# A change to a kernel

A Trainium2 kernel in raw Bass. Each change is traced through the code before it is run; then its result is given, and at the end why.

## The inputs

From the reference program:

~~~python
D_MODEL = 1024
BATCH = 1
SEQ = 256
DEPTH = 2
N_MIXERS = 2
N_ATTN_LAYERS = (DEPTH + 1) // 2
N_SGU_LAYERS = DEPTH // 2
N_HEADS = 16
N_KV_HEADS = 4
HEAD_DIM = 64
Q_PER_KV = N_HEADS // N_KV_HEADS
WINDOW = 128
BLOCK = 128
Q_DIM = N_HEADS * HEAD_DIM
KV_DIM = N_KV_HEADS * HEAD_DIM
QKV_DIM = Q_DIM + 2 * KV_DIM
ALIBI_MAX_BIAS = 8.0
CHUNK = 128
SGU_HALF = 3 * D_MODEL
N_SGU_GROUPS = 8
SGU_GROUP_DIM = SGU_HALF // N_SGU_GROUPS
D_FF = 2816
CONV_WIDTH = 3
EPS = 1e-6
DEPTH_2 = 1
D_SSM = D_MODEL
SSM_HEAD_DIM = 64
SSM_HEADS = D_SSM // SSM_HEAD_DIM
SSM_GROUPS = 2
SSM_STATE = 128
CONV_WIDTH_2 = 5
D_XBC = D_SSM + 2 * SSM_GROUPS * SSM_STATE
ATTN_HEAD_DIM = 64
ATTN_HEADS = D_MODEL // ATTN_HEAD_DIM
ATTN_KV_HEADS = 4
D_ATTN = ATTN_HEADS * ATTN_HEAD_DIM
D_KV = ATTN_KV_HEADS * ATTN_HEAD_DIM
D_MIX = D_SSM + D_ATTN
D_FF_2 = 4 * D_MODEL
IN_SIZES = (D_SSM, D_XBC, 2 * SSM_HEADS, D_ATTN, D_KV, D_KV)
D_IN = sum(IN_SIZES)
_drawn_inputs = setup_inputs
def setup_inputs(seed=0):
    out = dict(first_inputs(seed))
    for name, value in second_inputs(seed + 1).items():
        if name != "x":
            out[name + "_2"] = value
    return out
def setup_inputs(seed=0):
    import zlib
    import numpy as np
    out = dict(_drawn_inputs(seed))
    spreads = {}
    factors = {'sgu_ln_g': 3.365,
     'sgu_ln_b': 8.0,
     'ffn_conv_b': 3.192,
     'conv_b_2': 8.0,
     'd_skip_2': 5.5,
     'ssm_norm_2': 2.898,
     'attn_sink_2': 8.0,
     'norm_mlp_post_2': 3.059}
    for name, (base, spread) in spreads.items():
        noise = np.random.default_rng([zlib.crc32(name.encode()), seed]).standard_normal(out[name].shape)
        drawn = base * np.exp(spread * noise) if base else spread * noise
        out[name] = __import__('jax').numpy.asarray(drawn.astype(out[name].dtype))
    for name, factor in factors.items():
        out[name] = (out[name] * factor).astype(out[name].dtype)
    return out
~~~

## The kernel

This version passes the check below. Parts that the changes do not touch are left out, as marked.

~~~python
import math
from collections import namedtuple
import concourse.bass as bass
import numpy as np
from concourse import mybir
F32 = mybir.dt.float32
F32R = mybir.dt.float32r
ACT = mybir.ActivationFunctionType
ALU = mybir.AluOpType
AX = mybir.AxisListType
P = 128
SEQ = 256
TT = SEQ // P
D = 1024
KT = D // P
EPS = 1e-6
HEADS, KV_HEADS, DH = 16, 4, 64
REP = HEADS // KV_HEADS
QT = HEADS * DH // P
KVT = KV_HEADS * DH // P
QKT = QT + KVT
QK_ORDER = [t for g in range(KVT) for t in (QT + g, *range(REP * g, REP * g + REP))]
HEAD_AT = [REP * (2 * (t // REP) + half) + t % REP for t in range(QT) for half in range(2)]
SLOPE = [2.0 ** (-8.0 * (h + 1) / HEADS) for h in HEAD_AT]
FT = 2816 // P
SG = 3072
SGT = SG // P
SGC = SG // 512
GROUPS = 8
XT = 1536 // P
MT = 4096 // P
RING = 6
WARM_FIRST, WARM = 2, 4
HELD = 4
UNIT = 1024
# ... lines 36 to 38 left out
N_SGV = N_FFN0 + 3 * FT
N_SGU = N_SGV + 4 * SGC
N_SGO = N_SGU + SGT
N_FFN1 = N_SGO + SGT
N_MIX = N_FFN1 + 3 * FT
N_Z = N_MIX + XT + QT + KVT + 2
N_WO2 = N_Z + KT
N_MLP = N_WO2 + 2 * KT
UNITS = N_MLP + 2 * MT
# ... lines 48 to 54 left out
M_SINK1, M_SINK2, M_BV, M_DTB, M_ALOG, M_SKIP, M_BS, MISC = np.cumsum(
# ... lines 56 to 59 left out
def build(nc, w, x_in, cols_in, misc_in, tables_in, rows_in, ws_in, wdt_in, out):
# ... lines 61 to 64 left out
    def signals(prefix, names):
        return namedtuple(prefix, names)(*(sem(f"{prefix}_{name}") for name in names.split()))
# ... lines 67 to 73 left out
    misc = sb("misc", [P, MISC])
    tab = sb("tab", [P, TABLES])
    row = sb("row", [P, 2, D])
# ... lines 77 to 79 left out
    st = sb("st", [P, 96])
    pad = sb("pad", [P, 2, SEQ + 4])
    arena = sb("arena", [P, 16640])
    ps = nc.alloc_psum_tensor("ps", [P, 8, 512], F32)
# ... lines 84 to 92 left out
    ident, le, gt, ge, lt, one = (tab[:, o:o + P] for o in (T_ID, T_LE, T_GT, T_GE, T_LT, T_ONE))
    ybuf = cut(0, TT, D)
# ... lines 95 to 98 left out
    unit_used = sem("unit_used")
# ... lines 100 to 116 left out
    def hi_to(act, n):
        while act_at[0] <= min(n, UNITS - 1):
            hi_of(act, act_at[0])
            act_at[0] += 1
    def lo_to(dve, n):
        while dve_at[0] <= min(n, UNITS - 1):
            lo_of(dve, dve_at[0])
            dve_at[0] += 1
# ... lines 125 to 128 left out
    def features(pe, n, o, i=0, pre=None):
        s = n % RING
        pe.wait_ge(lo_done, n + 1 + RING * i)
        for k in range(KT):
            if pre is not None:
                pe.wait_ge(pre.lo, pre.base + k + 1)
            c = slice(k * P, (k + 1) * P)
            mm = three(pe, o, w_hi[:, s, c], w_lo[:, s, c], a_hi[:, k, :], a_lo[:, k, :],
                       k == 0, k == KT - 1)
        mm.then_inc(unit_used, 1)
    def tokens(pe, n, o, k0, nk, width, i=0, pre=None, tiles=range(TT)):
        s = n % RING
        pe.wait_ge(lo_done, n + 1 + RING * i)
        for k in range(nk):
            if pre is not None:
                pe.wait_ge(pre.lo, pre.base + k0 + k + 1)
            c = slice(k * width, (k + 1) * width)
            for tt in tiles:
                t = slice(tt * P, (tt + 1) * P)
                mm = three(pe, o[tt], a_hi[:, k0 + k, t], a_lo[:, k0 + k, t],
                           w_hi[:, s, c], w_lo[:, s, c], k0 + k == 0, k0 + k == KT - 1)
        if tiles[-1] == TT - 1:
            mm.then_inc(unit_used, 1)
    def accumulate(pe, n, slot, first, last, i=0, tiles=range(TT)):
        s = n % RING
        if tiles[0] == 0:
            pe.wait_ge(lo_done, n + 1 + RING * i)
        for tt in tiles:
# ... lines 157 to 160 left out
                    mm = pe.matmul(ps[:, 2 * tt + c, :], a[:, slot, t],
                                   b[:, s, c * 512:(c + 1) * 512], start=f, stop=z)
        if tiles[-1] == TT - 1:
            mm.then_inc(unit_used, 1)
# ... lines 165 to 171 stand in the diff
    ROW = cut(16384, SEQ)
    EPS_COL = st[:, 90:91]
    def turn_pe(pe, q, base=4):
        for k in range(KT):
            if k % 4 == 0:
                pe.wait_ge(q.scaled, 2 * TT * q.n + TT * (k // 4 + 1))
            for tt in range(TT):
                mm = pe.transpose(turned(k, base)[:, tt * P:(tt + 1) * P], ybuf[:, tt, k * P:(k + 1) * P], ident)
            if k % 2:
                mm.then_inc(q.turned, 1)
    def keep_warm(pe, products, bank, *after):
        pe.wait_ge(*after)
        for _ in range(products):
            pe.matmul(ps[:, bank, 0:P], ident, ident, start=True, stop=True)
    def norm_squares(act, q, view, done, c0):
        for tt in range(TT):
            act.wait_ge(*done(tt))
            if tt:
                act.wait_ge(q.sum, TT * q.n + tt)
            act.activation(junk[:, :], view(tt), ACT.Square,
                           accum_out=st[:, c0 + tt:c0 + tt + 1]).then_inc(q.sum, 1)
    def norm_root(act, q, c0):
        act.wait_ge(q.mean, q.n + 1)
        act.activation(st[:, c0 + 4:c0 + 6], st[:, c0 + 2:c0 + 4], ACT.Sqrt).then_inc(q.root, 1)
# ... lines 196 to 198 left out
    def norm_mean(dve, q, c0):
        dve.wait_ge(q.sum, TT * (q.n + 1))
        dve.tensor_scalar(st[:, c0 + 2:c0 + 4], st[:, c0:c0 + 2], 1.0 / D, EPS,
                          ALU.mult, ALU.add).then_inc(q.mean, 1)
# ... lines 203 to 209 left out
    def scale_dve(dve, q, c0, src):
        for h in range(2):
            c = slice(h * D // 2, (h + 1) * D // 2)
            for tt in range(TT):
                dve.tensor_scalar(ybuf[:, tt, c], src[:, tt, c], st[:, c0 + 6 + tt:c0 + 7 + tt], None,
                                  ALU.mult).then_inc(q.scaled, 1)
    def turned(k, base=4):
# ... lines 217 to 219 left out
    def halves_act(act, q, g, base=4, tiles=range(KT)):
        for k in tiles:
            act.wait_ge(q.turned, KT // 2 * q.n + k // 2 + 1)
            act.activation(a_hi[:, k, :], turned(k, base), ACT.Copy, scale=gain(g, k)).then_inc(q.hi, 1)
    def halves_dve(dve, q, g, base=4):
        for k in range(KT):
            dve.wait_ge(q.hi, KT * q.n + k // 2 * 2 + 2)
            dve.scalar_tensor_tensor(a_lo[:, k, :], turned(k, base), gain(g, k),
                                     a_hi[:, k, :].bitcast(F32), ALU.mult,
                                     ALU.subtract).then_inc(q.lo, 1)
    def update(n, n_last):
        return Update(n, n_last, *post_sems, next_sems)
    acc = [ps[:, 2 * tt:2 * tt + 2, :].rearrange("p a b -> p (a b)") for tt in range(TT)]
    def acc_ready(eng, u, tt):
        if tt:
            eng.wait_ge(unit_used, u.n_last + 1)
        else:
            eng.wait_ge(u.tile0, u.n + 1)
    def after(u):
        return Pre(u.next.lo, 2 * KT * u.n + KT)
    def tile(tt):
        return slice(tt * P, (tt + 1) * P)
    def held_pe(pe, u, held, ready, first, turn_early):
        for n, slot in held:
            ready(slot)
            mm = accumulate(pe, n, slot, first and n == held[0][0], n == u.n_last, tiles=(0,))
        mm.then_inc(u.tile0, 1)
# ... lines 247 to 253 stand in the diff
        bank, c = (6, 7, 1, 2)[k // 2] if tt else 4 + k // 4, k % 2 if tt else k % 4
# ... lines 255 to 268 stand in the diff
            mm = pe.matmul(ps[:, bank, tile(tt)], st[:, 14 + tt:15 + tt].to_broadcast([P, P]), ident,
                           start=True, stop=True)
        mm.then_inc(u.next.row, 1)
    def row_dve(dve, rows, bank):
        dve.wait_ge(next_sems.row, rows)
        dve.tensor_copy(ROW, ps[:, bank, 0:SEQ]).then_inc(next_sems.row_out, 1)
        dve.wait_ge(next_sems.row_out, rows)
    def post_act(act, u, tt, bias):
        if bias:
            act.wait_ge(u.biased, tt + 1)
        else:
            acc_ready(act, u, tt)
        act.activation(junk[:, :], ybuf[:, tt, :] if bias else acc[tt], ACT.Square,
                       accum_out=st[:, tt:tt + 1]).then_inc(u.sum, 1)
        act.wait_ge(u.sum, TT * u.n + tt + 1)
        act.activation(st[:, 4 + tt:5 + tt], st[:, tt:tt + 1], ACT.Sqrt, bias=EPS_COL,
                       scale=1.0 / D).then_inc(u.root, 1)
    def next_act(act, u, tt):
        act.wait_ge(u.added, 4 * u.n + 2 * tt + 2)
        act.activation(junk[:, :], x[:, tt, :], ACT.Square,
                       accum_out=st[:, 8 + tt:9 + tt]).then_inc(u.next.sum, 1)
        act.wait_ge(u.next.sum, TT * u.n + tt + 1)
        act.activation(st[:, 12 + tt:13 + tt], st[:, 8 + tt:9 + tt], ACT.Sqrt, bias=EPS_COL,
                       scale=1.0 / D).then_inc(u.next.root, 1)
    def hi_tile_act(act, u, tt, g, tiles=range(KT)):
        for k in tiles:
            act.wait_ge(u.next.turned, KT * (TT * u.n + tt) + spun_with(tt, k))
            act.activation(a_hi[:, k, tile(tt)], spun(tt, k), ACT.Copy,
                           scale=gain(g, k)).then_inc(u.next.hi, 1)
    def lo_tile_dve(dve, u, tt, g):
        for k in range(KT):
            dve.wait_ge(u.next.hi, KT * (TT * u.n + tt) + spun_with(tt, k))
            dve.scalar_tensor_tensor(a_lo[:, k, tile(tt)], spun(tt, k), gain(g, k),
                                     a_hi[:, k, tile(tt)].bitcast(F32), ALU.mult,
                                     ALU.subtract).then_inc(u.next.lo, 1)
    def add_dve(dve, u, tt, r, bias):
        acc_ready(dve, u, tt)
        if tt == 0:
            dve.wait_ge(row_loaded[r % 2], 16 * (r // 2 + 1))
        if bias is not None:
            if tt == 0:
                dve.wait_ge(row_loaded[bias % 2], 16 * (bias // 2 + 1))
            dve.tensor_tensor(ybuf[:, tt, :], acc[tt], row[:, bias % 2, :], ALU.add).then_inc(u.biased, 1)
            dve.wait_ge(u.biased, tt + 1)
            term = cut(3072 + tt * D, D)
            for h in range(2):
                dve.tensor_tensor(term[:, half(h)], ybuf[:, tt, half(h)], row[:, r % 2, half(h)],
                                  ALU.mult).then_inc(u.term, 1)
            dve.wait_ge(u.term, 2 * tt + 2)
            dve.wait_ge(u.root, tt + 1)
            dve.reciprocal(st[:, 6 + tt:7 + tt], st[:, 4 + tt:5 + tt]).then_inc(u.inv, 1)
            dve.wait_ge(u.inv, tt + 1)
            for h in range(2):
                dve.scalar_tensor_tensor(x[:, tt, half(h)], term[:, half(h)], st[:, 6 + tt:7 + tt],
                                         x[:, tt, half(h)], ALU.mult, ALU.add).then_inc(u.added, 1)
            return
        dve.wait_ge(u.sum, TT * u.n + tt + 1)
        for h in range(2):
            dve.tensor_tensor(ybuf[:, tt, half(h)], acc[tt][:, half(h)], row[:, r % 2, half(h)],
                              ALU.mult).then_inc(u.term, 1)
            if h == 0:
                dve.wait_ge(u.root, TT * u.n + tt + 1)
                dve.reciprocal(st[:, 6 + tt:7 + tt], st[:, 4 + tt:5 + tt]).then_inc(u.inv, 1)
                dve.wait_ge(u.inv, TT * u.n + tt + 1)
            dve.wait_ge(u.term, 4 * u.n + 2 * tt + h + 1)
            dve.scalar_tensor_tensor(x[:, tt, half(h)], ybuf[:, tt, half(h)], st[:, 6 + tt:7 + tt],
                                     x[:, tt, half(h)], ALU.mult, ALU.add).then_inc(u.added, 1)
    def half(h):
        return slice(h * D // 2, (h + 1) * D // 2)
# ... lines 338 to 350 stand in the diff
        next_act(act, u, 0)
        if bias:
            post_act(act, u, 1, bias)
            hi_tile_act(act, u, 0, g)
        else:
            hi_tile_act(act, u, 0, g)
            post_act(act, u, 1, bias)
        hi_tile_act(act, u, 1, g)
        hi_to(act, u.n_last + 4)
        next_act(act, u, 1)
        act.preload_act_table(following)
        hi_to(act, u.n_last + RING)
    def update_dve(dve, u, g, r, bias=None):
        add_dve(dve, u, 0, r, bias)
        if bias is None:
            lo_tile_dve(dve, u, 0, g)
            add_dve(dve, u, 1, r, bias)
        else:
            add_dve(dve, u, 1, r, bias)
            lo_tile_dve(dve, u, 0, g)
        next_inverse(dve, u, 0)
# ... lines 372 to 396 stand in the diff
        for tt in range(TT):
            post_act(act, u, tt, False)
    def last_update_dve(dve, u, r):
        for tt in range(TT):
            add_dve(dve, u, tt, r, None)
    F_CV, F_GL, F_PR, F_GR = cut(3072, 2, SEQ), cut(3584, 2, SEQ), cut(4096, 2, SEQ), cut(4608, 2, SEQ)
    def ffn_sems(name):
        return signals(name, "copied conv gelu scaled product hi lo")
# ... lines 405 to 418 left out
    def ffn_pe(pe, f, n0, u, following, turn_early=True):
        for n in range(2):
            features(pe, n0 + n, ps[:, 3 * n, 0:SEQ], pre=after(u))
        row_pe(pe, u, 1)
        ffn_in_pe(pe, f, n0, 1)
        ffn_in_pe(pe, f, n0, 2)
        pe.wait_ge(next_sems.row_out, f_row[f])
        pe.wait_ge(f.lo, 1)
        accumulate(pe, f_out(n0, 0), f_slot(0), True, False)
        ffn_in_pe(pe, f, n0, 3)
        pe.wait_ge(f.lo, 2)
        accumulate(pe, f_out(n0, 1), f_slot(1), False, False)
        with pe.Fori(0, (FT - 6) // 2) as i:
            for t in (4, 5):
                ffn_in_pe(pe, f, n0, t, i)
                pe.wait_ge(f.lo, t - 1 + 2 * i)
                accumulate(pe, f_out(n0, t - 2), f_slot(t), False, False, i)
        ffn_in_pe(pe, f, n0, FT - 2)
        ffn_in_pe(pe, f, n0, FT - 1)
        held = [(f_out(n0, t), f_slot(t)) for t in range(FT - HELD, FT)]
        held_pe(pe, following, held, lambda slot: pe.wait_ge(f.lo, FT - HELD + [s for _, s in held].index(slot) + 1),
                False, turn_early)
# ... lines 441 to 510 left out
    A_Q, A_K, A_V = cut(3072, QT, SEQ), cut(5120, KVT, SEQ), cut(5632, TT, KV_HEADS * DH)
    def qk_bank(j):
        return 4 + j % 4 if j else 0
    def qk1_pe(pe, j, pre=None):
# ... lines 515 to 521 left out
    def qk1_dve(dve, j):
        dve.wait_ge(unit_used, N_QKV1 + j + 1)
        is_k, g = j % (1 + REP) == 0, j // (1 + REP)
        dst = A_K[:, g, :] if is_k else A_Q[:, j - 1 - g, :]
# ... lines 526 to 529 left out
        for tt in range(TT):
# ... lines 531 to 610 left out
    def attn_normalise(eng, q, first, g, b, done):
        seen, at, width = attn_plan(first)
        s = A_S[:, g % 3, :, at[b]:at[b] + P * len(seen[b])]
        inv = stq[:, g % 2, 6, b * REP:(b + 1) * REP].rearrange("p (r a) -> p r a", a=1)
# ... lines 615 to 619 left out
    def attn_dve(dve, q, first, m_sink):
        seen, at, width = attn_plan(first)
        dist = tab[:, T_D1:T_D1 + width] if first else tab[:, T_D2:T_D2 + width]
        def maxima(g):
# ... lines 624 to 641 left out
            two = lambda k: stat(k).rearrange("p (b r) -> p b r", b=TT)
# ... lines 643 to 740 left out
    G_V, G_U = cut(0, TT, SG), cut(TT * SG, SGT, SEQ)
# ... lines 742 to 744 left out
    L_SUM, L_SQ, L_TOT, L_NEG, L_VSUM, L_VAR, L_ROOT, L_INV, L_SHIFT = 0, 12, 24, 26, 28, 30, 32, 34, 36
    g_sem = signals("sgu", "v u u_scaled masked rows rows_out stat square root vn mixed affine gated product hi lo")
# ... lines 747 to 754 left out
    def sgu_spatial(pe, j, i=0):
# ... lines 756 to 761 left out
                G_WS[:, bass.ds(g + 2 * i, 1), :].rearrange("p a t -> p (a t)")
            mm = pe.matmul(ps[:, 4 + j % 3, c * P:(c + 1) * P], G_VN[:, j % 3, c, :], rhs,
                           start=True, stop=True)
# ... lines 765 to 771 stand in the diff
        pe.wait_ge(g_sem.masked, 1)
        for h in range(2):
            mm = pe.matmul(ps[:, 6 + h, :], one, G_WS[:, 4 * h:4 * h + 4, :], start=True, stop=True)
# ... lines 775 to 777 left out
        row_pe(pe, u, 6)
# ... lines 779 to 792 left out
        pe.wait_ge(next_sems.row_out, 2)
# ... lines 794 to 798 left out
        def out_tile(j, i=0):
            pe.wait_ge(g_sem.lo, j + 1 + 6 * i)
# ... lines 801 to 817 left out
    def sgu_act(act):
# ... lines 819 to 841 left out
        def pair(p, i, split):
            split(0)
            act.wait_ge(g_sem.u_scaled, p + 1 + 3 * i)
            dst = G_U[:, 2 * p:2 * p + 2, :] if isinstance(i, int) else G_U[:, bass.ds(2 * p + 6 * i, 2), :]
# ... lines 846 to 848 left out
        def vn(j, i=0):
            if j >= 3:
                act.wait_ge(g_sem.mixed, j - 2 + 6 * i)
            for tt in range(TT):
                src = G_V[:, tt, j * P:(j + 1) * P] if isinstance(i, int) else \
                    G_V[:, tt, bass.ds(j * P + 6 * P * i, P)]
                act.activation(G_VN[:, j % 3, tt, :], src, ACT.Identity,
                               bias=lns[:, L_SHIFT + tt:L_SHIFT + tt + 1],
                               scale=lns[:, L_INV + tt:L_INV + tt + 1]).then_inc(g_sem.vn, 1)
# ... lines 858 to 977 left out
    def sgu_pool(pool):
        def affine(j):
# ... lines 980 to 985 left out
            pool.tensor_tensor(G_AFF[:, b, :], G_AFF[:, b, :], misc[:, M_BS + g * P:M_BS + (g + 1) * P],
                               ALU.add).then_inc(g_sem.affine, 1)
# ... lines 988 to 991 left out
    S_X, S_B, S_F = cut(6144, TT, D), cut(8192, TT, 256), cut(8704, 4, SEQ)
    S_T, S_XDD, S_ST = cut(9728, 2, 512), cut(10752, 512), cut(11264, 2, 512)
    S_E, S_LA, S_CB = cut(12288, 4, 512), cut(14336, 2, 512), cut(15360, 2, 2, P)
    S_CV, S_SL = cut(12288, 2, SEQ), cut(12800, 2, SEQ)
    S_Z = cut(12288, TT, D)
    x_sem = signals("xbc", "copied conv silu turned moved")
# ... lines 998 to 1007 stand in the diff
                pe.wait_ge(x_sem.moved, j - 1)
            for tt in range(TT):
# ... lines 1010 to 1019 stand in the diff
                turn(j - 1)
# ... lines 1021 to 1033 stand in the diff
            dst = S_X[:, :, j * P:(j + 1) * P] if j < 8 else S_B[:, :, (j - 8) * P:(j - 7) * P]
            act.activation(dst, ps[:, 6 + j % 2, 0:SEQ].rearrange("p (a b) -> p a b", a=TT),
# ... lines 1036 to 1045 stand in the diff
            if j == DT_STEP:
                dt_act(act)
            if j == DT_SUMS + 1:
                decay_act(act)
            act.wait_ge(x_sem.conv, 5 * j + 5)
# ... lines 1051 to 1061 stand in the diff
            dve.tensor_scalar(S_CV[:, b, :], pad[:, b, 0:SEQ], cols[:, c:c + 1], cols[:, c + 5:c + 6],
                              ALU.mult, ALU.add).then_inc(x_sem.conv, 1)
            for k in range(1, 5):
                dve.wait_ge(x_sem.conv, 5 * j + k)
                dve.scalar_tensor_tensor(S_CV[:, b, :], pad[:, b, k:k + SEQ], cols[:, c + k:c + k + 1],
                                         S_CV[:, b, :], ALU.mult, ALU.add).then_inc(x_sem.conv, 1)
            lo_to(dve, x_unit(j) + 6)
            if j == DT_STEP:
                dt_dve(dve)
# ... lines 1071 to 1080 stand in the diff
    d_sem = signals("dt", "w_hi w_lo product step exp ln sums decay")
    V_A, V_NEG, V_E, V_U, V_L, V_D, V_EQ, V_D2, V_RD, V_T, V_DT, V_DA = range(12)
    def dt_pe(pe):
        pe.wait_ge(d_sem.w_lo, 1)
        for tt in range(TT):
            t = slice(tt * P, (tt + 1) * P)
            for k in range(KT):
                mm = three(pe, ps[:, 1, 32 * tt:32 * tt + 32], a_hi[:, k, t], a_lo[:, k, t],
# ... lines 1089 to 1105 stand in the diff
        act.activation(ex[:, :, :].rearrange("p a b -> p (a b)"), ps[:, 1, 128:192], ACT.Exp).then_inc(d_sem.decay, 1)
    def dt_dve(dve):
        v = lambda k: dts[:, k, :]
        two = lambda k: v(k).rearrange("p (a b) -> p a b", a=TT)
        row32 = lambda t, o: t[:, o:o + 32].rearrange("p (a b) -> p a b", a=1).to_broadcast([P, TT, 32])
        step = [0]
        def then(ins):
            ins.then_inc(d_sem.step, 1)
# ... lines 1114 to 1120 stand in the diff
        then(dve.tensor_scalar(v(V_D), v(V_U), 1.0, None, ALU.subtract))
        then(dve.tensor_scalar(v(V_EQ), v(V_U), 1.0, None, ALU.is_equal))
        then(dve.tensor_tensor(v(V_D2), v(V_D), v(V_EQ), ALU.add))
        then(dve.reciprocal(v(V_RD), v(V_D2)))
        then(dve.tensor_tensor(v(V_T), v(V_E), v(V_RD), ALU.mult))
        dve.wait_ge(d_sem.ln, 1)
        then(dve.tensor_tensor(v(V_D), v(V_L), v(V_EQ), ALU.add))
# ... lines 1128 to 1130 left out
    s_sem = signals("ssd", "la diff exp m pair cb cb_out decayed xdd state state_out off scaled skipped t y comb")
# ... lines 1132 to 1134 left out
    def eight(v):
        return v.rearrange("p (h e) -> p h e", h=8)
    def y_of(n):
        return ybuf[:, n % 2, (n // 2) * 512:(n // 2 + 1) * 512]
# ... lines 1139 to 1145 stand in the diff
            if b >= 2:
                pool.wait_ge(s_sem.diff, b - 1)
            o = 32 * c + 16 * d + 8 * g + 4 * q
            mask = (gt, lt)[d].rearrange("p (a b) -> p a b", a=1).to_broadcast([P, 4, P])
            pool.tensor_tensor(S_LA[:, b % 2, :].rearrange("p (h t) -> p h t", h=4), mask,
                               heads_bc(dts[:, V_DA, o:o + 4], 4, P), ALU.mult).then_inc(s_sem.la, 1)
            if b % 2 and 3 <= b <= 9:
                n = (b - 3) // 2
                pool.wait_ge(x_sem.moved, XT - 2)
# ... lines 1155 to 1157 left out
    def ssd_pe(pe):
# ... lines 1159 to 1191 left out
        def off(k):
            g, c = k // 2, k % 2
            pe.wait_ge(s_sem.state_out, k + 1)
            if g:
# ... lines 1196 to 1202 stand in the diff
            diff(4 * k + 1)
            state(k)
            diff(4 * k + 2)
            if k:
# ... lines 1207 to 1211 left out
    def ssd_act(act):
        act.wait_ge(x_sem.silu, XT)
        for k in range(4):
            g = k // 2
            for b in range(4 * k, 4 * k + 4):
# ... lines 1217 to 1220 left out
                if b % 4 == 1:
# ... lines 1222 to 1224 left out
                    act.activation(S_ST[:, k % 2, :], ps[:, 7, :], ACT.Copy).then_inc(s_sem.state_out, 1)
            if k % 2:
                for n in (2 * g, 2 * g + 1):
# ... lines 1228 to 1230 left out
                    for h in range(8):
                        o = slice(h * DH, (h + 1) * DH)
                        ins = act.activation(S_T[:, n % 2, o], ps[:, 2 + n % 2, o], ACT.Copy,
                                             scale=ex[:, 2 + n % 2, 8 * g + h:8 * g + h + 1])
                    ins.then_inc(s_sem.scaled, 1)
    def ssd_dve(dve):
# ... lines 1237 to 1246 left out
        for k in range(4):
# ... lines 1248 to 1264 left out
            for q in range(2):
                for d in range(2):
                    b = 4 * k + 2 * q + d
                    dve.wait_ge(s_sem.exp, b + 1)
                    for h in range(4):
                        e = S_E[:, b % 4, h * P:(h + 1) * P]
                        t = 32 * c + 16 * d + 8 * g + 4 * q + h
                        ins = dve.scalar_tensor_tensor(e, e, dts[:, V_DT, t:t + 1], S_CB[:, k % 2, d, :],
# ... lines 1273 to 1275 left out
                dve.tensor_tensor(S_E[:, 2 * q, :], S_E[:, 2 * q, :], S_E[:, 2 * q + 1, :],
                                  ALU.add).then_inc(s_sem.pair, 1)
# ... lines 1278 to 1280 left out
    z_sem = signals("z", "silu gated")
    def z_pe(pe, c, k):
        tokens(pe, N_Z + 4 * c + k, [ps[:, 4 + 2 * c, :], ps[:, 5 + 2 * c, :]], 2 * k, 2, 512)
    def z_act(act, c):
# ... lines 1285 to 1291 stand in the diff
            dve.tensor_tensor(ybuf[:, tt, :], ybuf[:, tt, :], S_Z[:, tt, :], ALU.mult).then_inc(z_sem.gated, 1)
    def wo2(pe, k):
        if k >= KT:
            pe.wait_ge(at2.lo, (k - KT) // 2 + 1)
# ... lines 1296 to 1298 left out
    def attn2_pe(pe):
# ... lines 1300 to 1303 left out
        pe.wait_ge(at2.qk, QKT)
# ... lines 1305 to 1312 left out
        pe.wait_ge(z_sem.silu, 2)
# ... lines 1314 to 1316 left out
        for h in range(0, HEADS, 2):
            if h == MIX_TURN - 1:
                pe.wait_ge(at2.biased, HEADS)
                turn_pe(pe, mix, 0)
            if h == 8:
                pe.wait_ge(mix.lo, KT * (mix.n + 1))
# ... lines 1323 to 1395 left out
    m_sem = signals("mlp", "scaled square hi lo")
# ... lines 1397 to 1404 left out
    def mlp_pe(pe, u, following):
        def up(t, i=0, pre=None):
            if t >= 4:
                pe.wait_ge(m_sem.scaled, t - 2 + 3 * i)
            features(pe, m_up(t), ps[:, m_bank(t, i), 0:SEQ], i, pre)
        def down(t, i=0):
            pe.wait_ge(m_sem.lo, t + 1 + 3 * i)
            accumulate(pe, m_down(t), m_slot(t), t == 0, False, i)
        up(0, pre=after(u))
# ... lines 1414 to 1420 stand in the diff
                up(t, i)
                down(t - 2, i)
        up(MT - 2)
        up(MT - 1)
        held = [(m_down(t), m_slot(t)) for t in range(MT - HELD, MT)]
        held_pe(pe, following, held,
                lambda slot: pe.wait_ge(m_sem.lo, MT - HELD + [s for _, s in held].index(slot) + 1), False, False)
    def mlp_act(act):
        def step(t, i, split):
            split(0)
            act.wait_ge(m_sem.square, t + 1 + 3 * i)
            if 3 <= t < MT - 1:
                act.wait_ge(unit_used, m_down(t - 3) + 1 + RING * i)
            act.activation(a_hi[:, m_slot(t), :], M_PR[:, t % 3, :], ACT.Copy).then_inc(m_sem.hi, 1)
            split(1)
        mlp_steps(act, step, hi_of, hi_to, act_at)
    def mlp_dve(dve):
        def step(t, i, split):
            dve.wait_ge(unit_used, m_up(t) + 1 + RING * i)
            dve.tensor_tensor(M_RL[:, t % 3, :], ps[:, m_bank(t, i), 0:SEQ], ROW, ALU.mult).then_inc(m_sem.scaled, 1)
            dve.wait_ge(m_sem.scaled, t + 1 + 3 * i)
            dve.scalar_tensor_tensor(M_PR[:, t % 3, :], M_RL[:, t % 3, :], 0.0, M_RL[:, t % 3, :],
                                     ALU.max, ALU.mult).then_inc(m_sem.square, 1)
            split(0)
            dve.wait_ge(m_sem.hi, t + 1 + 3 * i)
# ... lines 1446 to 1452 stand in the diff
        for t in range(2):
            step(t, 0, lambda j, t=t: half_to(eng, N_MLP + 6 + t))
        step(2, 0, lambda j: half_to(eng, m_up(2) + 6 + j))
        with eng.Fori(0, (MT - 5) // 3) as i:
            for t in (3, 4, 5):
                step(t, i, lambda j, t=t: half_of(eng, m_up(t) + 6 + j, i))
# ... lines 1459 to 1462 left out
    updates = [update(n, begins - 1) for n, begins in enumerate((N_FFN0, N_SGV, N_FFN1, N_MIX, N_MLP, UNITS))]
    ffn = [ffn_sems("ffn0"), ffn_sems("ffn1")]
    f_row = {ffn[0]: 1, ffn[1]: 3}
    at1, at2 = attn_sems("attn1"), attn_sems("attn2")
    x_rows, out_rows = (v.rearrange("(t p) d -> p t d", p=P) for v in (x_in, out))
    with nc.Block() as block:
        @block.sync
        def _(sp):
# ... lines 1471 to 1474 left out
            with sp.Fori(0, UNITS // RING - 1) as i:
                for s in range(RING):
                    sp.wait_ge(lo_done, s + 1 + RING * i)
                    sp.dma_start(raw[:, s, :], w[bass.ds(i * RING + RING + s, 1)].rearrange("a p n -> p (a n)")
                                 ).then_inc(raw_loaded[s], 16)
            for n in range(2 * TT):
                sp.wait_ge(post_sems.added, 4 * 5 + n + 1)
                sp.dma_start(out_rows[:, n // 2, half(n % 2)], x[:, n // 2, half(n % 2)]).then_inc(out_done, 16)
# ... lines 1483 to 1521 left out
        def _(act):
            act.dma_start(ident, tables_in[:, T_ID:T_ID + P]).then_inc(ident_loaded, 16)
# ... lines 1524 to 1530 left out
            act.dma_start(misc[:, 0:M_BS], misc_in[:, 0:M_BS].to_broadcast([P, M_BS])).then_inc(early_loaded, 16)
# ... lines 1532 to 1534 left out
            act.activation(wdt_hi[:], wdt[:], ACT.Copy).then_inc(d_sem.w_hi, 1)
            hi_to(act, N_FFN0 + 1)
            act.wait_ge(pad_ready, 2)
            update_act(act, updates[0], 1, True, ACT.Gelu_apprx_tanh)
            ffn_act(act, ffn[0], N_FFN0)
            update_act(act, updates[1], 2, False, ACT.Gelu_apprx_tanh)
# ... lines 1541 to 1547 stand in the diff
            attn2_act(act)
            hi_to(act, N_MLP + 1)
            update_act(act, updates[4], 5, False, ACT.Copy)
            mlp_act(act)
            last_update_act(act, updates[5])
        @block.vector
        def _(dve):
# ... lines 1555 to 1560 left out
            dve.wait_ge(d_sem.w_hi, 1)
            dve.tensor_tensor(wdt_lo[:], wdt[:], wdt_hi[:].bitcast(F32), ALU.subtract).then_inc(d_sem.w_lo, 1)
            lo_to(dve, N_FFN0 + 1)
            update_dve(dve, updates[0], 1, 1, 0)
            dve.wait_ge(pad_ready, 2)
            ffn_dve(dve, ffn[0], N_FFN0, 0)
            update_dve(dve, updates[1], 2, 2)
# ... lines 1568 to 1575 stand in the diff
            lo_to(dve, N_MLP + 1)
            update_dve(dve, updates[4], 5, 5)
            mlp_dve(dve)
            last_update_dve(dve, updates[5], 6)
        @block.tensor
        def _(pe):
            keep_warm(pe, WARM_FIRST, 7, ident_loaded, 16)
            for tt in range(TT):
                keep_warm(pe, WARM_FIRST, 7, first.sum, tt + 1)
            turn_pe(pe, first)
            attn1_pe(pe)
            def settle(u, *tiles):
# ... lines 1588 to 1605 stand in the diff
            mlp_pe(pe, updates[4], updates[5])
def head_order():
    return np.concatenate([np.arange(h * DH, (h + 1) * DH) for h in HEAD_AT])
def as_features(m):
    k, n = m.shape
    return m.reshape(KT, P, n // P, P).transpose(2, 1, 0, 3).reshape(n // P, P, KT * P)
def as_tokens(m, width):
    k, n = m.shape
    nk = UNIT // width
    v = m.reshape(KT // nk, nk, P, n // width, width).transpose(3, 0, 2, 1, 4)
    return v.reshape(-1, P, UNIT)
def as_rows(m):
    return m.reshape(-1, P, D)
def interleave(groups):
    return np.stack(groups, 1).reshape(-1, P, UNIT)
# ... lines 1621 to 1626 left out
def qkv_units(q, k, v):
    return np.concatenate([as_features(q[:, head_order()]), as_features(k), as_tokens(v, 256)])
def tiles(v):
# ... lines 1630 to 1634 left out
    before = np.where(f > p, p + P - f, FAR)
# ... lines 1636 to 1651 left out
def layouts(v):
    order = head_order()
    qkv, win2 = v["attn_w_qkv"][0], v["w_in_2"][0]
    z, xbc, dt, q2, k2, v2 = np.split(win2, np.cumsum([D, XT * P, 32, QT * P, 256]), 1)
    wout2 = v["w_out_2"][0]
    up, down = as_features(v["w_up_2"][0]), as_rows(v["w_down_2"][0])
    w = np.concatenate([
        qkv_units(qkv[:, :D], qkv[:, D:D + 256], qkv[:, D + 256:])[QK_ORDER + [QKT, QKT + 1]],
        as_rows(v["attn_w_o"][0][order]),
        ffn_units(v["ffn_w_in"][0], v["ffn_w_out"][0]),
        as_tokens(v["sgu_w_in"][0][:, SG:], 512),
# ... lines 1663 to 1669 stand in the diff
    ])
    bq = v["attn_b_qkv"][0]
    gains = [v["norm_mix_pre"][0], v["norm_ffn_pre"][0], v["norm_mix_pre"][1], v["norm_ffn_pre"][1],
             v["norm_mix_pre_2"][0], v["norm_mlp_pre_2"][0], v["ssm_norm_2"][0]]
    conv = np.concatenate([v["ffn_conv_w"], v["ffn_conv_b"][:, None]], 1)
    conv = conv.reshape(2, 4, FT, P).transpose(3, 0, 2, 1).reshape(P, -1)
    xc = np.concatenate([v["conv_w_2"][0], v["conv_b_2"]], 0).reshape(6, XT, P).transpose(2, 1, 0).reshape(P, -1)
# ... lines 1677 to 1679 left out
    misc = np.concatenate([v["attn_sinks"][0][HEAD_AT], v["attn_sink_2"][0][HEAD_AT], bq[D + 256:], v["dt_bias_2"].ravel(),
# ... lines 1681 to 1687 left out
~~~

## The check

Each version is built for the chip and then run in the instruction-level simulator with its race detector on. The run must end, and the outputs must be finite and agree with the reference within bounds. A version can fail by a data race, a semaphore race, a deadlock, NaN or inf, wrong values, a read of memory that it has not written, or a refusal by the build. The simulator fills memory that was never written with NaN and refuses most reads of bytes that still belong to an earlier tile.

## Change 1, to the kernel above

~~~diff
--- before.py
+++ after.py
@@ -165,7 +165,7 @@
         return mm
     pre_sems = signals("pre", "sum mean root inv scaled turned hi lo")
     post_sems = signals("post", "tile0 biased term sum root inv added")
-    next_sems = signals("next", "sum root inv scaled turned hi lo row row_out")
+    next_sems = signals("next", "sum root inv turned hi lo row row_out")
     Norm = namedtuple("Norm", "n sum mean root inv scaled turned hi lo")
     Pre = namedtuple("Pre", "lo base")
     Update = namedtuple("Update", "n n_last tile0 biased term sum root inv added next")
@@ -247,7 +247,7 @@
         for n, slot in held[:-1]:
             accumulate(pe, n, slot, first and n == held[0][0], False, tiles=(1,))
         if turn_early:
-            turn_tile_pe(pe, u, 0, x)
+            turn_tile_pe(pe, u, 0)
         n, slot = held[-1]
         accumulate(pe, n, slot, False, True, tiles=(1,))
     def spun(tt, k):
@@ -255,14 +255,11 @@
         return ps[:, bank, c * P:(c + 1) * P]
     def spun_with(tt, k):
         return k // 2 * 2 + 2 if tt else k // 4 * 4 + 4
-    def turn_tile_pe(pe, u, tt, src):
+    def turn_tile_pe(pe, u, tt):
         for k in range(KT):
             if k % 4 == 0:
-                if src is x:
-                    pe.wait_ge(u.added, 4 * u.n + 2 * tt + k // 4 + 1)
-                else:
-                    pe.wait_ge(u.next.scaled, 2 * tt + k // 4 + 1)
-            pe.transpose(spun(tt, k), src[:, tt, k * P:(k + 1) * P], ident).then_inc(u.next.turned, 1)
+                pe.wait_ge(u.added, 4 * u.n + 2 * tt + k // 4 + 1)
+            pe.transpose(spun(tt, k), x[:, tt, k * P:(k + 1) * P], ident).then_inc(u.next.turned, 1)
     def row_pe(pe, u, bank):
         for tt in range(TT):
             pe.wait_ge(u.next.inv, TT * u.n + tt + 1)
@@ -338,13 +335,6 @@
     def next_inverse(dve, u, tt):
         dve.wait_ge(u.next.root, TT * u.n + tt + 1)
         dve.reciprocal(st[:, 14 + tt:15 + tt], st[:, 12 + tt:13 + tt]).then_inc(u.next.inv, 1)
-    def scale_tile_dve(dve, u, tt):
-        next_inverse(dve, u, tt)
-        dve.wait_ge(u.next.inv, TT * u.n + tt + 1)
-        dve.wait_ge(u.added, 4 * u.n + 2 * tt + 2)
-        for h in range(2):
-            dve.tensor_scalar(ybuf[:, tt, half(h)], x[:, tt, half(h)], st[:, 14 + tt:15 + tt], None,
-                              ALU.mult).then_inc(u.next.scaled, 1)
     def update_act(act, u, g, bias, following):
         act.preload_act_table(ACT.Sqrt)
         post_act(act, u, 0, bias)
@@ -372,25 +362,6 @@
         lo_tile_dve(dve, u, 1, g)
         lo_to(dve, u.n_last + 4)
         next_inverse(dve, u, 1)
-        lo_to(dve, u.n_last + RING)
-    def scaled_update_act(act, u, g, following):
-        act.preload_act_table(ACT.Sqrt)
-        post_act(act, u, 0, False)
-        next_act(act, u, 0)
-        post_act(act, u, 1, False)
-        hi_tile_act(act, u, 0, g, range(4))
-        next_act(act, u, 1)
-        act.preload_act_table(following)
-        hi_tile_act(act, u, 0, g, range(4, KT))
-        hi_tile_act(act, u, 1, g)
-        hi_to(act, u.n_last + RING)
-    def scaled_update_dve(dve, u, g, r):
-        add_dve(dve, u, 0, r, None)
-        scale_tile_dve(dve, u, 0)
-        add_dve(dve, u, 1, r, None)
-        scale_tile_dve(dve, u, 1)
-        lo_tile_dve(dve, u, 0, g)
-        lo_tile_dve(dve, u, 1, g)
         lo_to(dve, u.n_last + RING)
     def last_update_act(act, u):
         act.preload_act_table(ACT.Sqrt)
@@ -765,7 +736,7 @@
         mm.then_inc(g_sem.mixed, 1)
     def sgu_pe(pe, u):
         sgu_v_pe(pe, 0, range(2), Pre(u.next.lo, 2 * KT * u.n), (0,))
-        turn_tile_pe(pe, u, 1, x)
+        turn_tile_pe(pe, u, 1)
         sgu_v_pe(pe, 0, range(2), after(u), (1,))
         sgu_v_pe(pe, 0, range(2, 4), after(u))
         sgu_v_pe(pe, 1)
@@ -998,10 +969,11 @@
     def xbc_dst(j):
         return S_SL[:, j % 2, :] if j < 8 else S_F[:, j - 8, :]
     def x_unit(j):
-        return N_MIX + 2 * j
+        return N_MIX + 2 + (2 * j if j < QKT else j + QKT)
     def x_bank(j):
-        return 4 + j % 2 if j else 0
-    def mixer_in_pe(pe, pre, q):
+        return 4 + j % 2
+    V_BANKS = (0, 3)
+    def mixer_in_pe(pe, u, q):
         def turn(j):
             pe.wait_ge(x_sem.silu, j + 1)
             if j >= 2:
@@ -1010,10 +982,17 @@
                 mm = pe.transpose(ps[:, 6 + j % 2, tt * P:(tt + 1) * P],
                                   xbc_dst(j)[:, tt * P:(tt + 1) * P], ident)
             mm.then_inc(x_sem.turned, 1)
+        def v(tt, pre):
+            for h in range(2):
+                tokens(pe, N_MIX + h, [ps[:, b, 0:256] for b in V_BANKS], 4 * h, 4, 256, pre=pre, tiles=(tt,))
+        v(0, Pre(u.next.lo, 2 * KT * u.n))
+        turn_tile_pe(pe, u, 1)
+        v(1, after(u))
+        row_pe(pe, u, 2)
         for j in range(XT):
             if j >= 2:
                 pe.wait_ge(x_sem.copied, j - 1)
-            features(pe, x_unit(j), ps[:, x_bank(j), 0:SEQ], pre=None if j else pre)
+            features(pe, x_unit(j), ps[:, x_bank(j), 0:SEQ])
             if j == 0:
                 dt_pe(pe)
             if 1 <= j < XT - 1:
@@ -1021,13 +1000,13 @@
             if j == DT_SUMS:
                 dt_sums_pe(pe)
             if j < QKT:
-                if j >= 2:
+                if j == 0:
+                    pe.wait_ge(next_sems.row_out, 4)
+                elif j == 1:
+                    pe.wait_ge(q.v, TT)
+                else:
                     pe.wait_ge(q.qk, j - 1)
                 features(pe, x_unit(j) + 1, ps[:, 2 + j % 2, 0:SEQ])
-            else:
-                if j == QKT:
-                    pe.wait_ge(d_sem.decay, 1)
-                tokens(pe, x_unit(j) + 1, [ps[:, 0, 0:256], ps[:, 1, 0:256]], 4 * (j - QKT), 4, 256)
     def mixer_in_act(act):
         def move(j):
             act.wait_ge(x_sem.turned, j + 1)
@@ -1036,10 +1015,6 @@
                            ACT.Copy).then_inc(x_sem.moved, 1)
         for j in range(XT):
             hi_to(act, x_unit(j) + 5)
-            act.wait_ge(unit_used, x_unit(j) + 1)
-            if j >= 2:
-                act.wait_ge(x_sem.conv, 5 * (j - 1))
-            act.activation(pad[:, j % 2, 2:2 + SEQ], ps[:, x_bank(j), 0:SEQ], ACT.Copy).then_inc(x_sem.copied, 1)
             if 2 <= j < XT:
                 move(j - 2)
             hi_to(act, x_unit(j) + 6)
@@ -1051,11 +1026,18 @@
             if 2 <= j < 8:
                 act.wait_ge(x_sem.turned, j - 1)
             act.activation(xbc_dst(j), S_CV[:, j % 2, :], ACT.Silu).then_inc(x_sem.silu, 1)
-    def mixer_in_dve(dve, q):
+    def mixer_in_dve(dve, q, u):
+        row_dve(dve, 4, 2)
+        for tt in range(TT):
+            dve.wait_ge(unit_used, N_MIX + 2)
+            dve.tensor_scalar(A_V[:, tt, :], ps[:, V_BANKS[tt], 0:256], st[:, 14 + tt:15 + tt], None,
+                              ALU.mult).then_inc(q.v, 1)
         for j in range(XT):
             lo_to(dve, x_unit(j) + 5)
             c = C_XBC + 6 * j
             b = j % 2
+            dve.wait_ge(unit_used, x_unit(j) + 1)
+            dve.tensor_tensor(pad[:, b, 2:2 + SEQ], ps[:, x_bank(j), 0:SEQ], ROW, ALU.mult).then_inc(x_sem.copied, 1)
             dve.wait_ge(x_sem.copied, j + 1)
             if j >= 2:
                 dve.wait_ge(x_sem.silu, j - 1)
@@ -1071,10 +1053,8 @@
             if j < QKT:
                 dve.wait_ge(unit_used, x_unit(j) + 2)
                 dst = A_Q[:, j, :] if j < QT else A_K[:, j - QT, :]
-                dve.tensor_scalar(dst, ps[:, 2 + j % 2, 0:SEQ], DH ** -0.5 if j < QT else 1.0, None,
-                                  ALU.mult).then_inc(q.qk, 1)
-        dve.wait_ge(unit_used, N_Z)
-        dve.tensor_copy(A_V[:, :, :], ps[:, 0:2, 0:256]).then_inc(q.v, TT)
+                dve.scalar_tensor_tensor(dst, ps[:, 2 + j % 2, 0:SEQ], DH ** -0.5 if j < QT else 1.0, ROW,
+                                         ALU.mult, ALU.mult).then_inc(q.qk, 1)
     dts = sb("dts", [P, 12, 64])
     ex = sb("ex", [P, 4, HEADS])
     ea = sb("ea", [P, 32])
@@ -1089,17 +1069,17 @@
                            wdt_hi[:, k, :], wdt_lo[:, k, :], k == 0, k == KT - 1)
         mm.then_inc(d_sem.product, 1)
     def dt_sums_pe(pe):
-        pe.wait_ge(d_sem.step, 12)
+        pe.wait_ge(d_sem.step, 13)
         da = dts[:, V_DA, :].rearrange("p (a b) -> p a b", a=TT)
         for n, (m, c, d) in enumerate(((gt, 0, 0), (lt, 1, 1), (ge, 0, 1), (le, 1, 0))):
             mm = pe.matmul(ps[:, 1, 128 + 16 * n:144 + 16 * n], m, da[:, c, 16 * d:16 * d + 16],
                            start=True, stop=True)
         mm.then_inc(d_sem.sums, 1)
     def dt_act(act):
-        act.wait_ge(d_sem.step, 2)
+        act.wait_ge(d_sem.step, 3)
         act.activation(dts[:, V_E, :], dts[:, V_NEG, :], ACT.Exp).then_inc(d_sem.exp, 1)
         act.activation(ea[:, :], misc[:, M_ALOG:M_ALOG + 32], ACT.Exp).then_inc(d_sem.exp, 1)
-        act.wait_ge(d_sem.step, 3)
+        act.wait_ge(d_sem.step, 4)
         act.activation(dts[:, V_L, :], dts[:, V_U, :], ACT.Ln).then_inc(d_sem.ln, 1)
     def decay_act(act):
         act.wait_ge(d_sem.sums, 1)
@@ -1114,7 +1094,9 @@
             step[0] += 1
             dve.wait_ge(d_sem.step, step[0])
         dve.wait_ge(d_sem.product, 1)
-        then(dve.tensor_tensor(two(V_A), ps[:, 1, 0:64].rearrange("p (a b) -> p a b", a=TT), row32(misc, M_DTB), ALU.add))
+        for tt in range(TT):
+            then(dve.scalar_tensor_tensor(two(V_A)[:, tt, :], ps[:, 1, 32 * tt:32 * tt + 32], st[:, 14 + tt:15 + tt],
+                                          misc[:, M_DTB:M_DTB + 32], ALU.mult, ALU.add))
         then(dve.scalar_tensor_tensor(v(V_NEG), v(V_A), -1.0, v(V_A), ALU.mult, ALU.min))
         dve.wait_ge(d_sem.exp, 2)
         then(dve.tensor_scalar(v(V_U), v(V_E), 1.0, None, ALU.add))
@@ -1139,7 +1121,7 @@
     def x_of(n):
         return S_X[:, n % 2, (n // 2) * 512:(n // 2 + 1) * 512]
     def ssd_pool(pool):
-        pool.wait_ge(d_sem.step, 12)
+        pool.wait_ge(d_sem.step, 13)
         for b in range(16):
             k, q, d = b // 4, b // 2 % 2, b % 2
             g, c = k // 2, k % 2
@@ -1196,7 +1178,8 @@
                 pe.wait_ge(s_sem.scaled, 2 - c)
             pe.matmul(ps[:, 2 + (1 - c), :], S_F[:, 2 + g, (1 - c) * P:(2 - c) * P], S_ST[:, c, :],
                       start=True, stop=True).then_inc(s_sem.off, 1)
-        pe.wait_ge(at2.v, TT)
+        pe.wait_ge(x_sem.moved, XT - 2)
+        pe.wait_ge(at2.qk, QKT)
         for k in range(4):
             products(k)
             diff(4 * k)
@@ -1285,7 +1268,7 @@
         for tt in range(TT):
             act.wait_ge(unit_used, N_Z + 4 * c + 4)
             act.activation(S_Z[:, tt, c * 512:(c + 1) * 512], ps[:, 4 + 2 * c + tt, :],
-                           ACT.Silu).then_inc(z_sem.silu, 1)
+                           ACT.Silu, scale=st[:, 14 + tt:15 + tt]).then_inc(z_sem.silu, 1)
     def z_dve(dve):
         dve.wait_ge(z_sem.silu, 4)
         for tt in range(TT):
@@ -1414,7 +1397,7 @@
         row_pe(pe, u, 1)
         up(1)
         up(2)
-        pe.wait_ge(next_sems.row_out, 4)
+        pe.wait_ge(next_sems.row_out, 5)
         down(0)
         with pe.Fori(0, (MT - 5) // 3) as i:
             for t in (3, 4, 5):
@@ -1446,7 +1429,7 @@
             dve.tensor_tensor(a_lo[:, m_slot(t), :], M_PR[:, t % 3, :], a_hi[:, m_slot(t), :].bitcast(F32),
                               ALU.subtract).then_inc(m_sem.lo, 1)
             split(1)
-        row_dve(dve, 4, 1)
+        row_dve(dve, 5, 1)
         mlp_steps(dve, step, lo_of, lo_to, dve_at)
     def mlp_steps(eng, step, half_of, half_to, at):
         half_to(eng, N_MLP + 5)
@@ -1541,7 +1524,7 @@
             sgu_act(act)
             update_act(act, updates[2], 3, False, ACT.Gelu_apprx_tanh)
             ffn_act(act, ffn[1], N_FFN1)
-            scaled_update_act(act, updates[3], 4, ACT.Silu)
+            update_act(act, updates[3], 4, False, ACT.Silu)
             mixer_in_act(act)
             hi_to(act, N_Z + 5)
             ssd_act(act)
@@ -1568,8 +1551,8 @@
             sgu_dve(dve)
             update_dve(dve, updates[2], 3, 3)
             ffn_dve(dve, ffn[1], N_FFN1, 1)
-            scaled_update_dve(dve, updates[3], 4, 4)
-            mixer_in_dve(dve, at2)
+            update_dve(dve, updates[3], 4, 4)
+            mixer_in_dve(dve, at2, updates[3])
             lo_to(dve, N_Z + 5)
             ssd_dve(dve)
             attn2_dve(dve)
@@ -1588,18 +1571,13 @@
                 keep_warm(pe, WARM, 0, u.sum, TT * u.n + 2)
                 keep_warm(pe, WARM, 0, u.inv, TT * u.n + 2)
                 for tt in tiles:
-                    turn_tile_pe(pe, u, tt, x)
+                    turn_tile_pe(pe, u, tt)
             settle(updates[0], 0, 1)
             ffn_pe(pe, ffn[0], N_FFN0, updates[0], updates[1])
             sgu_pe(pe, updates[1])
             settle(updates[2], 1)
-            ffn_pe(pe, ffn[1], N_FFN1, updates[2], updates[3], False)
-            keep_warm(pe, WARM, 0, updates[3].sum, TT * 3 + 2)
-            turn_tile_pe(pe, updates[3], 0, ybuf)
-            keep_warm(pe, WARM, 0, updates[3].added, 4 * 3 + 4)
-            keep_warm(pe, WARM, 0, updates[3].next.sum, TT * 3 + 2)
-            turn_tile_pe(pe, updates[3], 1, ybuf)
-            mixer_in_pe(pe, after(updates[3]), at2)
+            ffn_pe(pe, ffn[1], N_FFN1, updates[2], updates[3])
+            mixer_in_pe(pe, updates[3], at2)
             ssd_pe(pe)
             attn2_pe(pe)
             settle(updates[4], 1)
@@ -1663,7 +1641,9 @@
         as_features(v["sgu_w_in"][0][:, :SG]),
         as_rows(v["sgu_w_out"][0]),
         ffn_units(v["ffn_w_in"][1], v["ffn_w_out"][1]),
-        np.stack([as_features(xbc), qkv_units(q2, k2, v2)], 1).reshape(-1, P, UNIT),
+        as_tokens(v2, 256),
+        interleave([as_features(xbc)[:QKT], qkv_units(q2, k2, v2)[:QKT]]),
+        as_features(xbc)[QKT:],
         as_tokens(z, 512),
         as_rows(np.concatenate([wout2[:D], wout2[D:][order]])),
         lagged([up], down),
~~~

### Trace

1. Hunks in order.
- `next_sems` loses `scaled`. `turn_tile_pe` loses `src` and always reads `x`, waiting on `u.added`.
- `scale_tile_dve`, `scaled_update_act` and `scaled_update_dve` go. Update 3 uses `update_act`/`update_dve`.
- `x_unit` becomes `N_MIX + 2 + ...`, `x_bank` is 4 or 5, and `V_BANKS = (0, 3)`.
- `mixer_in_pe` does v first, tile by tile, then `row_pe(pe, u, 2)`. The q/k waits change and the tail tokens go.
- The pad copy moves from ACT to DVE with a ROW multiply. A_V is written early, scaled by st[14+tt]. q/k take ROW.
- dt gets two V_A steps, so step waits rise by 1. `ssd_pe` swaps its `at2.v` wait for `moved` and `qk`.
- z takes a scale. MLP row counts go 4 to 5. ffn1 turns early, and `settle`-like warm products go. Weights are reordered.

2. Is every consumer of the unnormalised a_hi rescaled? The inverse rms now stays out of a_hi, since `hi_tile_act` uses only `gain(g, k)`. v multiplies by `st[:, 14 + tt:15 + tt]` per token partition. xBC multiplies by ROW before the convolution and its bias. q and k use `ALU.mult, ALU.mult` with ROW. dt scales before adding `M_DTB`. z uses `scale=` inside Silu. That is all five parts of the projection.

3. Unit numbering. v2 in 256-wide tokens is 2 units of 4 k-tiles, matching `tokens(pe, N_MIX + h, ..., 4 * h, 4, 256)`. Then 10 pairs (xbc_j, qk_j) start at N_MIX+2: j=0 gives 2 and 3, j=9 gives 20 and 21. j=10 gives 22 and j=11 gives 23. The total of 24 equals XT+QT+KVT+2, so N_Z follows directly.

4. Row counters. ffn0 uses 1, sgu waits 2, ffn1 uses 3, the mixer calls `row_dve(dve, 4, 2)`, and the MLP uses 5. Each `row_pe` increments `row` once. These agree with `f_row` and both edited fives.

5. Early turn in ffn1. `held_pe` turns tile 0 into banks 4 and 5 after waiting on `added` 13 and 14. DVE reaches those from `tile0` without needing the last held accumulate. DVE's `lo_tile_dve(0)` precedes `add_dve(1)`, and ACT's `hi_tile_act(0)` precedes `post_act(1)`. Both need only the early turn, so no cycle forms. a_hi writes touch tile-0 columns, while the last held products read tile 1.

6. v on tile 0. It writes bank 0, which was acc[0]. Its wait is `next.lo` 48+k+1. DVE increments that after add 0, and after ACT's hi, which follows `post_act(0)` with its own `u.sum` wait. Bank 0 is therefore read out. Weight units N_MIX and N_MIX+1 must be converted before tile 1 is turned; the ffn look-ahead lines are left out. sgu's printed opening has the same call shape after the same ffn functions, but whether the look-ahead suffices is not readable.

7. Turn of tile 1 uses banks 6, 7, 1 and 2. For k=4 it waits `added` 16, so both halves of acc[1] have been read by DVE. ACT's read is behind `u.sum`, which `add_dve` waits for. v on tile 1 then waits `next.lo` 57 to 64 and writes bank 3, the freed second half of acc[1]. Only this pass increments `unit_used`, by two.

8. `row_pe` overwrites bank 2, where spun(1, 6) and spun(1, 7) sat. `lo` 64 came from v(1), so DVE's last read is finished, and ACT's hi read preceded it. Its wait for `next.inv` 8 needs `next_act(1)`, behind `hi_to(N_MIX+3)`. That reuses a slot last held by unit N_MIX-3, which the held pass has released. No deadlock there.

9. Banks in the loop. q at j=0 takes bank 2 after `row_out` 4. j=1 takes bank 3 after `q.v` 2. j=2 onward waits `qk` j-1. x at j=0 and 1 uses banks 4 and 5, whose spun tile-0 data were consumed before v(0) ended. j>=2 waits `copied` j-1, now raised by DVE after its read. dt's bank 1 is free after tile 1's lo. Turns in banks 6 and 7 are also behind that lo.

10. Could DVE and PE now wait on each other? At j=5 DVE waits `unit_used` for x(5). PE's x(5) needs `copied` 4, from DVE's j=3. PE's turn(4) needs silu 5, from conv(4), before DVE's j=5. DVE's q read at j=4 needs q(4), which PE issues before x(5). ACT's `hi_to(x_unit(5)+5)` needs q(4) used, and `+6` needs x(5). At j=10, `+5` needs q(9). At j=11, `+6` is N_Z+5 and needs x(11). Everything points backward.

11. pad on DVE. The write at j follows the convolution reads of j-2 on the same queue, and those were ordered by the chain of `conv` waits. The read after write is closed by `dve.wait_ge(x_sem.copied, j + 1)`. The second operand ROW is SBUF, so there is one PSUM input.

12. dt steps. V_A raises 1 and 2, NEG 3, U 4. Exp waits 3, Ln waits 4, and sums and pool wait 13. `then` counts itself. st[14+tt] is ordered because `row_dve` waits on PE, which waited on `inv`. ACT's z reaches it through `unit_used`. The next writer of those columns is the mix norm on DVE, `norm_dve(dve, mix, 8)`.

13. Removed waits. A_V at 5632–6144 lies below S_X, and its new early write overlaps no printed mixer buffer. The `decay` wait left with the v tokens. Previously PE at j=10 needed `decay` before x(11), while ACT at j=11 needed x(11) to copy. So `decay_act` ran by j=10, and `moved` 10 comes from ACT's j=11.

14. `ssd_pe` start. `qk` 10 covers banks 2, 3 and 0 on DVE; `moved` 10 covers 6 and 7. Is DVE's read of bank 5 at j=11 covered? move(9) precedes ACT's conv wait for j=11, so these two waits alone do not cover it. products reads the C tiles S_F[2] and S_F[3]. The old `at2.v` did not imply silu 12 on ACT, so what orders PE behind it must stand in the lines left out. A wait for silu 12 implies conv 60 and hence `copied` 12. Which bank is written before it is not printed. This is the remaining doubt, not an established race.

15. No fault follows from printed lines. The riskiest access is ssd's first PSUM write against DVE's last copy out of bank 5, with the closing wait among unseen lines. For the new bank-2 row broadcast, the closing line is `v(1, after(u))` through its `next.lo` waits, then `pe.wait_ge(next_sems.row_out, 4)`. The version is expected to pass.

Verdict before the run: it passes the check (chance of passing: 82 in 100).

### Result

The version failed with a data race.

~~~text
PsumBankConflict: PSUM bank conflict (core 0): PE WRITE(ps) and the earlier DVE READ(ps) both use PSUM bank 5, partitions 0-31, and nothing orders them: the earlier instruction is DVE instruction #896 and engine PE is only synchronized with DVE instructions through #894.
Prior Instruction I-3697 : DVE TensorTensor wait:S[unit_used]>=248 out=[dt.float32@pad_set+262:[[520, 128], [1, 256]]] in=[dt.float32@ps_set+2560:[[4096, 128], [1, 256]], dt.float32@arena_set+16384:[[16640, 128], [1, 256]]] op=AluOpType.mult  update:S[xbc_copied]++1
Current Instruction I-7967 :  PE Matmult wait:S[ssd_la]>=2 out=[dt.float32@ps_set+2560:[[4096, 128], [1, 128]]] in=[dt.float32@tab_set+384:[[1664, 128], [1, 128]], dt.float32@arena_set+14848:[[16640, 128], [1, 128]]] start_tensor_calc=True stop_tensor_calc=True tile_size=(128, 128) tile_position=(0, 0) 
~~~

## Trying a fix

Step 14 named this access. DVE #896 (I-3697) reads bank 5 for `copied` at j=11; PE's I-7967, with `ssd_la` at 2, writes that bank, ordered only through #894. PE needs `x_sem.copied` at `XT` before the first `diff`; `moved` 10 already covers bank 4.

~~~diff
--- before.py
+++ after.py
@@ -1180,4 +1180,5 @@
                       start=True, stop=True).then_inc(s_sem.off, 1)
         pe.wait_ge(x_sem.moved, XT - 2)
+        pe.wait_ge(x_sem.copied, XT)
         pe.wait_ge(at2.qk, QKT)
         for k in range(4):
~~~

`copied` reaches 12 only when DVE's last read of bank 5 is complete, so every `ssd_pe` write follows it. That read needs only ROW, earlier DVE work and the unit of x(11), which PE has issued before this wait, so no cycle is added and no count changes. The remaining risk is a later fault in the SSD, attention or z phases, which the stopped run may have hidden; their printed orders look sound. Chance of passing: 87 in 100.

The patched version passed the check.

The run confirms that one wait for `copied` at `XT` closes the fault, and that no later phase fails this check; the patched version was not run on a chip. It cures the fault and keeps the whole change. "Before the first `diff`" asks for slightly too much: the bank-5 write is likely `diff(1)`. A wait just ahead of `diff(4 * k + 1)`, not tried, would leave `products(0)` and `diff(0)` free to overlap that read.

## Why change 1 failed

Before the change, `pe.wait_ge(at2.v, TT)` protected the bank: DVE raised `q.v` last, after conv work that had waited for `copied` 12, then raised by ACT's read. The rule is that two engines' accesses to one PSUM bank and quadrant need order. The Trainium skill's PSUM page says TensorE and VectorE on one bank and quadrant at once raise `PSUM_COLLISION` and a colliding read returns wrong data, so the copy could come out wrong on a chip too (not run).

The trace in hindsight. Step 14 asked the right question, "Is DVE's read of bank 5 at j=11 covered?", and correctly found that `moved` 10 and `qk` 10 do not cover it. It then argued that `products` reads `S_F[2]` and `S_F[3]`, so what orders PE behind silu 12 "must stand in the lines left out". That much is sound, since `products` needs those tiles, but it does not say where PE is first ordered behind silu 12. The run shows that nothing that implies silu 12 comes before the bank-5 write.

The printed `g, c = k // 2, k % 2` and `S_F[:, 2 + g, ...]` suggest that k=0 and k=1 use group 0 only, whose C tile is `S_F[2]`, made by silu 11. Silu 12 is likely first needed at k=2, long after `diff(1)`. Silu 11 implies only conv 55, the end of j=10.

The step also considered the old `at2.v` wait only for silu. The removed `dve.tensor_copy(A_V[:, :, :], ...).then_inc(q.v, TT)` stood after the whole DVE loop, so that wait had covered `copied` 12. Step 13 listed the removed `decay` wait but not this one. Step 15 then took the closing wait to be "among unseen lines" and turned an open gap into a pass.

To carry over. When a wait is dropped or replaced, a semaphore's increment moves earlier, or a PSUM read moves to another engine, list every bank read the old wait covered. Then check that the new waits cover each of them, down to the last loop trip, on the engine that now reads.
